# A change to a kernel

A Trainium2 kernel in Tile for eight cores. Each change is traced through the code before it is run; then its result is given, and at the end why.

## The inputs

From the reference program:

~~~python
D_MODEL = 1024
BATCH = 1
SEQ = 256
DEPTH = 2
CTX_LEN = 256
GRID_W = 64
HG_HEADS = 4
HG_DK = 128
HG_DV = 128
HG_WIDTH = HG_HEADS * HG_DK
POOL_WINDOWS = (2, 4, 8, 16)
POOL_GROUPS = len(POOL_WINDOWS)
POOL_WIDTH = 512
POOL_GD = POOL_WIDTH // POOL_GROUPS
D_FF = 2816
CHUNK = 64
N_MOD = 9
EPS = 1e-6
IN_SIZES = (HG_WIDTH, HG_WIDTH, HG_WIDTH, HG_HEADS * HG_DV, HG_HEADS * HG_DV, POOL_WIDTH, D_MODEL, D_MODEL)
IN_COLS = sum(IN_SIZES)
IN_SPLITS = tuple(int(s) for s in np.cumsum(IN_SIZES)[:-1])
kernel_name = 'hgrn2_pool_macaron_hybrid'
_drawn_inputs = setup_float32
def setup_float32(seed: int = 0) -> dict:
    key = jax.random.key(0)
    ks = jax.random.split(key, 19)
    nrm = lambda k, shape, s: jax.random.normal(k, shape, jnp.float32) * s
    return {
        'x': nrm(ks[0], (BATCH, SEQ, D_MODEL), 1.0),
        'c': nrm(ks[1], (BATCH, D_MODEL), 1.0),
        'ctx': nrm(ks[2], (BATCH, CTX_LEN, D_MODEL), 1.0),
        'c_ctx': nrm(ks[3], (D_MODEL,), 1.0),
        'ada_w': nrm(ks[4], (DEPTH, D_MODEL, N_MOD * D_MODEL), D_MODEL ** -0.5),
        'ada_b': nrm(ks[5], (DEPTH, N_MOD * D_MODEL), 0.02),
        'norm_w': 1.0 + nrm(ks[6], (DEPTH, 3, D_MODEL), 0.02),
        'ffn_wg': nrm(ks[7], (DEPTH, 2, D_MODEL, D_FF), D_MODEL ** -0.5),
        'ffn_wu': nrm(ks[8], (DEPTH, 2, D_MODEL, D_FF), D_MODEL ** -0.5),
        'ffn_wd': nrm(ks[9], (DEPTH, 2, D_FF, D_MODEL), D_FF ** -0.5),
        'w_in': nrm(ks[10], (DEPTH, D_MODEL, IN_COLS), D_MODEL ** -0.5),
        'lower_bounds': nrm(ks[11], (2, DEPTH, HG_WIDTH), 0.5),
        'hg_norm_w': 1.0 + nrm(ks[12], (DEPTH, HG_HEADS * HG_DV), 0.02),
        'pool_w': nrm(ks[13], (DEPTH, POOL_GROUPS, POOL_GD, POOL_GD), POOL_GD ** -0.5),
        'pool_scale': 1.0 + nrm(ks[14], (DEPTH, POOL_WIDTH), 0.02),
        'w_branch_a': nrm(ks[15], (DEPTH, HG_HEADS * HG_DV, D_MODEL), (HG_HEADS * HG_DV) ** -0.5),
        'w_branch_b': nrm(ks[16], (DEPTH, POOL_WIDTH, D_MODEL), POOL_WIDTH ** -0.5),
        'w_out': nrm(ks[17], (DEPTH, D_MODEL, D_MODEL), D_MODEL ** -0.5),
        'final_norm_w': 1.0 + nrm(ks[18], (D_MODEL,), 0.02),
    }
def setup_float32(seed=0):
    import zlib
    import numpy as np
    out = dict(_drawn_inputs(seed))
    spreads = {}
    factors = {'ctx': 5.795,
     'c_ctx': 4.887,
     'norm_w': 2.801,
     'lower_bounds': 8.0,
     'hg_norm_w': 8.0,
     'pool_scale': 6.244,
     'final_norm_w': 2.903}
    for name, (base, spread) in spreads.items():
        noise = np.random.default_rng([zlib.crc32(name.encode()), seed]).standard_normal(out[name].shape)
        drawn = base * np.exp(spread * noise) if base else spread * noise
        out[name] = __import__('jax').numpy.asarray(drawn.astype(out[name].dtype))
    for name, factor in factors.items():
        out[name] = (out[name] * factor).astype(out[name].dtype)
    return out
def setup_inputs():
    return {k: jnp.asarray(v).astype(jnp.bfloat16) for k, v in setup_float32(0).items()}
~~~

## The kernel

This version passes the check below.

~~~python
import heapq
import numpy as np
import ml_dtypes
import concourse.bass as bass
from concourse import mybir
BF = mybir.dt.bfloat16
F32 = mybir.dt.float32
I32 = mybir.dt.int32
AF = mybir.ActivationFunctionType
OP = mybir.AluOpType
CORES = ("core_a", "core_b", "hbm")
EPS = 1e-6
NT = 256
FFS = (128, 128, 96)
WINDOWS = (2, 4, 8, 16)
def input_shard_spec():
    return {
        "x": (None, CORES, None),
        "ctx": (None, CORES, None),
        "ffn_wg": (None, None, None, CORES),
        "ffn_wu": (None, None, None, CORES),
        "ffn_wd": (None, None, CORES, None),
        "w_branch_a": (None, None, CORES),
        "w_branch_b": (None, None, CORES),
        "w_out": (None, CORES, None),
    }
RS = (-0.6790247341842817, 2.85318260326312, 3.227890099941908, 2.189367514285346)
def _box(n, w):
    m = np.zeros((n, n))
    for i in range(n):
        lo, hi = max(i - w // 2, 0), min(i + w - w // 2, n)
        m[i, lo:hi] = 1.0 / (hi - lo)
    return m
def _mix_tables():
    out = np.zeros((8, 2, 128, 2, NT), np.float32)
    for r in range(8):
        for s in range(2):
            if r % 2 == 0:
                m = np.eye(NT)
            else:
                w = WINDOWS[r // 2]
                p = _box(NT, w) if s == 0 else np.kron(_box(4, w), _box(64, w))
                m = (p - np.eye(NT)).T
            out[r, s] = m.reshape(2, 128, NT).transpose(1, 0, 2)
    return out.reshape(8, 2, 128, 2 * NT).astype(ml_dtypes.bfloat16)
def _const_table():
    eye = np.eye(128)
    s = np.arange(128)
    masks = [eye]
    for b in (1, 2, 4, 8, 16, 32):
        c = np.arange(64)
        pair = c // b
        masks.append(((s[:, None] // b) == (2 * pair)[None, :]).astype(np.float64))
    eps = np.zeros((128, 144))
    eps[:, 128:] = np.tile(np.eye(16), (8, 1))
    for i, n in enumerate((1024, 128)):
        rest = np.float64(np.float32(EPS)) * n
        for r in range(3):
            eps[r, 64 * i:64 * i + 64] = np.float64(ml_dtypes.bfloat16(rest))
            rest -= eps[r, 64 * i]
    cols = [eye, np.full((128, 128), 1.0 / 1024), eps, np.full((128, 128), 1.0 / 128)] + masks
    return np.concatenate(cols, axis=1).astype(ml_dtypes.bfloat16)
class Op:
    __slots__ = ("i", "eng", "dur", "fn", "preds", "succs", "prio", "left", "ready", "start", "end", "inst", "tag", "gate", "group", "cols", "usesj", "fixed", "wait", "rel", "name")
    def __init__(self, i, eng, dur, fn, tag):
        self.i, self.eng, self.dur, self.fn, self.tag = i, eng, dur, fn, tag
        self.preds, self.succs = {}, []
        self.inst = None
        self.gate = None
class Program:
    LAT = {
        ("PE", "PE"): 0, ("PE", "DVE"): 196, ("PE", "ACT"): 197,
        ("DVE", "PE"): 149, ("DVE", "DVE"): 127, ("DVE", "ACT"): 150, ("DVE", "POOL"): 150,
        ("ACT", "PE"): 174, ("ACT", "DVE"): 175, ("ACT", "ACT"): 170,
        ("POOL", "DMA"): 340, ("SP", "DMA"): 1100, ("PE", "POOL"): 264, ("ACT", "POOL"): 199,
    }
    def __init__(self):
        self.ops = []
        self.track = {}
        self.group = (0, 0)
        self.loads = []
        self.sources = []
    @staticmethod
    def span(ap):
        if isinstance(ap, tuple):
            return ap
        name = ap.tensor.name
        try:
            dims = [list(d) for d in ap.ap]
            pstride = dims[0][0]
            off = int(ap.offset) % pstride if pstride else int(ap.offset)
            lo = hi = off
            for st, n in dims[1:]:
                if st >= 0:
                    hi += st * (n - 1)
                else:
                    lo += st * (n - 1)
            p0 = int(ap.offset) // pstride if pstride else 0
            return (name, lo, hi + 1, p0, p0 + dims[0][1])
        except Exception:
            return (name, 0, 1 << 30, 0, 128)
    def add(self, eng, dur, fn, reads, writes, tag=""):
        op = Op(len(self.ops), eng, dur, fn, tag)
        op.group, op.cols = self.group, 256.0 if tag == "mmu" else 0.0
        self.ops.append(op)
        def pred(p, raw):
            if p is op:
                return
            if p.eng == eng:
                lat = self.LAT.get((eng, eng), 100) if raw else 0
            else:
                lat = self.LAT.get((p.eng, eng), 180 if p.eng != "DMA" else (330 if p.tag == "send" else 950))
            op.preds[p] = max(op.preds.get(p, 0), lat)
        op.usesj = {self.span(a)[0] for a in reads + writes if self.span(a)[0].startswith("bank")}
        for a, wr in [(a, False) for a in reads] + [(a, True) for a in writes]:
            name, lo, hi, p0, p1 = self.span(a)
            bank = name.startswith("bank")
            if bank:
                lo, hi, p0, p1 = 0, 1 << 30, 0, 128
            lst = self.track.setdefault(name, [])
            for l2, h2, q0, q1, o2, w2 in lst:
                if l2 < hi and lo < h2 and q0 < p1 and p0 < q1 and (wr or w2 or (bank and o2.eng != eng)):
                    pred(o2, w2 or bank)
            if wr:
                lst[:] = [e for e in lst if not (lo <= e[0] and e[1] <= hi and p0 <= e[2] and e[3] <= p1)]
            lst.append((lo, hi, p0, p1, op, wr))
        return op
    def prepare(self, pace, rel):
        seen = set()
        for o in self.ops:
            o.succs = [x for x in o.fixed] if o.fixed else []
        for i, (o, d, g) in enumerate(self.loads):
            n = pace[g]
            o.wait = None
            if i >= n:
                o.wait = self.loads[i - n][0]
                self.loads[i - n][1].succs.append((o, 900))
            o.rel = None
            if g not in seen and rel[g] >= 0:
                o.rel = self.sources[rel[g]]
                o.rel.succs.append((o, 200))
            seen.add(g)
        for o in reversed(self.ops):
            o.prio = o.dur + max((lat + q.prio for q, lat in o.succs if q.i > o.i), default=0)
    def schedule(self, bias):
        ops = self.ops
        engs = ("ACT", "DMA", "DVE", "PE", "POOL", "SP")
        free = {e: 0.0 for e in engs}
        pend = {e: [] for e in engs}
        avail = {e: [] for e in engs}
        key = [0.0] * len(ops)
        for o in ops:
            o.left = len(o.preds) + (o.wait is not None) + (o.rel is not None)
            o.ready = 0.0
            key[o.i] = -o.prio - bias.get(o.group, 0.0)
            if not o.left:
                heapq.heappush(pend[o.eng], (0.0, o.i))
        done, end = 0, 0.0
        while done < len(ops):
            best = None
            for e in engs:
                if avail[e]:
                    t = free[e]
                elif pend[e]:
                    t = free[e] if free[e] > pend[e][0][0] else pend[e][0][0]
                else:
                    continue
                if best is None or t < best[0]:
                    best = (t, e)
            if best is None:
                return 1e12
            t, e = best
            pe, av = pend[e], avail[e]
            while pe and pe[0][0] <= t:
                r, i = heapq.heappop(pe)
                heapq.heappush(av, (r if e == "DMA" else key[i], i))
            _, i = heapq.heappop(av)
            o = ops[i]
            dur = o.dur
            if e == "PE":
                dur *= 16 / 13 if t > 15000 else 2.0
            o.start, o.end = t, t + dur
            free[e] = o.end
            if o.end > end:
                end = o.end
            done += 1
            for q, lat in o.succs:
                q.left -= 1
                r = o.end + lat
                if r > q.ready:
                    q.ready = r
                if not q.left:
                    heapq.heappush(pend[q.eng], (q.ready, q.i))
        return end
    def search(self, groups, seed=1, rounds=700):
        for o in self.ops:
            o.fixed, o.wait, o.rel = [], None, None
        for o in self.ops:
            for p, lat in o.preds.items():
                p.fixed.append((o, lat))
        rng = np.random.default_rng(seed)
        nl = 1 + max(g for _, _, g in self.loads)
        def run(x):
            self.prepare(x[1], x[2])
            return self.schedule(x[0])
        best = None
        for b0 in (0.0, 4000.0, 8000.0, 12000.0, 20000.0):
            for early, mid in ((5, 3), (4, 4), (3, 2)):
                pace = ([early] * 6 + [mid] * 4 + [2] * nl)[:nl]
                rel = ([-1] * 3 + [0, 1] + [-1] * 5 + [self.hold] * nl)[:nl]
                x = ({g: (b0 if g[1] == 0 else 0.0) for g in groups}, pace, rel)
                e = run(x)
                if best is None or e < best[0]:
                    best = (e, x)
        for k in range(rounds):
            bias, pace, rel = dict(best[1][0]), list(best[1][1]), list(best[1][2])
            if k % 3 == 0:
                g = rng.integers(nl)
                if rng.random() < 0.4:
                    pace[g] = int(rng.integers(1, 6))
                else:
                    rel[g] = int(rng.integers(-1, len(self.sources) * 2 // 3))
            else:
                for g in groups:
                    if rng.random() < 0.15:
                        bias[g] = bias[g] + float(rng.normal()) * 5000.0
            e = run((bias, pace, rel))
            if e < best[0]:
                best = (e, (bias, pace, rel))
        end = run(best[1])
        self.order = sorted(self.ops, key=lambda o: (o.start, o.i))
        return end
    def fill(self, banks):
        dead = {}
        for b in banks:
            acc = [o for o in self.order if b in o.usesj]
            sp, lo = [], 0.0
            for i, o in enumerate(acc):
                lo = max(lo, o.end)
                n = acc[i + 1] if i + 1 < len(acc) else None
                if n is None:
                    sp.append((lo, 1e12))
                elif n.eng == "PE" and o.eng != "PE" and n.start > lo and not any(
                        q.i < n.i and q.start >= n.start for q in acc[i + 1:]):
                    sp.append((lo, n.start))
            dead[b] = sp
        out, last = [], 0.0
        for o in self.order:
            if o.eng == "PE":
                g = o.start - last
                if g > 500.0 and last > 4000.0:
                    n = int((g - 300.0) / 131.0 * 0.75)
                    for b in banks:
                        if any(x + 50.0 <= last + 1.0 and o.start <= y for x, y in dead[b]):
                            out += [(last + 1.0 + 0.001 * k, b) for k in range(n)]
                            break
                last = max(last, o.end)
        return out
def _n(ap):
    n = 1
    for d in ap.shape[1:]:
        n *= d
    return n
def kernel(tc, ins, outs):
    nc = tc.nc
    G = [list(range(8))]
    pid = nc.partition_id()
    dirn = pid % 2
    head = pid // 2
    ctab = nc.inline_tensor(_const_table(), "ctab")
    mtab = nc.inline_tensor(_mix_tables(), "mtab")
    sel = np.zeros((8, 128, 2), np.float32)
    sel[0::2, :, 0] = 1.0
    sel[1::2, :, 1] = 1.0
    stab = nc.inline_tensor(sel, "stab")
    pg = Program()
    groups = [(0, 0)]
    def grp(s):
        pg.group = (len(groups), s)
        groups.append(pg.group)
    def is_ps(ap):
        return ap.tensor.name.startswith("bank")
    def mm(out, lhsT, rhs, start, stop):
        n = _n(rhs)
        o = pg.add("PE", max(25, n * 0.4167 + 2),
               lambda: nc.tensor.matmul(out, lhsT=lhsT, rhs=rhs, start=start, stop=stop, skip_group_check=True),
               [lhsT, rhs], [out], "mm")
        o.cols = n * lhsT.shape[0] / 128.0
    def act(out, in_, func, scale=1.0, bias=0.0):
        n = _n(in_)
        rd = [in_] + [a for a in (scale, bias) if not isinstance(a, float)]
        kw = {}
        if not isinstance(bias, float) or bias != 0.0:
            kw["bias"] = bias
        pg.add("ACT", 52 + 0.83 * n + (94 if len(rd) > 1 else 0) + (0 if is_ps(in_) else 42),
               lambda: nc.scalar.activation(out, in_, func, scale=scale, **kw), rd, [out], "act")
    def acopy(out, in_):
        pg.add("ACT", 52 + 0.83 * _n(in_) + (0 if is_ps(in_) else 42), lambda: nc.scalar.copy(out, in_), [in_], [out], "acopy")
    def vcopy(out, in_):
        n = _n(in_)
        f = 1.04 if is_ps(in_) else (0.26 if in_.dtype == BF else 0.52)
        pg.add("DVE", 67 + f * n, lambda: nc.vector.tensor_copy(out, in_), [in_], [out], "vcopy")
    def tt(out, a, b, op):
        pg.add("DVE", 67 + 1.04 * _n(out), lambda: nc.vector.tensor_tensor(out, a, b, op), [a, b], [out], "tt")
    def ts(out, in_, s1, s2, op0, op1=None):
        n = _n(out)
        rd = [in_] + [a for a in (s1, s2) if a is not None and not isinstance(a, float)]
        d = 67 + (1.04 if is_ps(in_) else 0.52) * n + 58 * (len(rd) - 1)
        def go():
            if op1 is None:
                return nc.vector.tensor_scalar(out, in_, s1, s2, op0)
            return nc.vector.tensor_scalar(out, in_, s1, s2, op0, op1)
        pg.add("DVE", d, go, rd, [out], "ts")
    def stt(out, a, s, b, op0, op1):
        n = _n(out)
        rd = [a, b] + ([] if isinstance(s, float) else [s])
        pg.add("DVE", 67 + 1.04 * n + 58 * (len(rd) - 2),
               lambda: nc.vector.scalar_tensor_tensor(out, a, s, b, op0, op1), rd, [out], "stt")
    def ptt(out, a, b, op):
        pg.add("POOL", 190 + 1.45 * _n(out), lambda: nc.gpsimd.tensor_tensor(out, a, b, op), [a, b], [out], "ptt")
    loads = pg.loads
    lgrp = [0]
    def load(out, in_, nbytes, eff=1.0):
        def go():
            i = nc.sync.dma_start(out=out, in_=in_)
            for w in (o.wait, o.rel):
                if w is not None:
                    tc.add_manual_dep(
                        i.ins, w.inst.ins.name,
                        mybir.DependencyInfo(mybir.DependencyClass.Sync, mybir.DependencyReason.DATA),
                        reason="pace loads")
            return i
        o = pg.add("SP", 400, go, [], [out], "load")
        d = pg.add("DMA", nbytes / 330.0 / eff, None, [], [out], "load")
        d.preds[o] = 1100
        if loads:
            o.preds[loads[-1][0]] = 0
        loads.append((o, d, lgrp[0]))
    def exchange(dst, src, nbytes, kw):
        sm = next(sems)
        def go():
            n = cc.remote_dma_broadcast_einops(dst, src, remote_sem=sm, **kw)
            cc.wait_inc(sm, n, acquire=[dst])
        o = pg.add("POOL", 60, go, [src], [dst], "send")
        d = pg.add("DMA", nbytes * 8 / 352.0, None, [src], [dst], "send")
        d.name = dst.tensor.name
        d.preds[o] = 340
        pg.sources.append(max((p for p in o.preds if p.eng in ("DVE", "ACT")), key=lambda p: p.i))
    def gather(dst, src):
        exchange(dst, src, src.shape[0] * _n(src) * (4 if src.dtype == F32 else 2), dict(repeat="R p f -> S p R f"))
    def a2a(dst, src):
        exchange(dst, src, src.shape[0] * _n(src) * 2 // 8, dict(rearrange="R p S f -> S p R f"))
    from contextlib import ExitStack
    with ExitStack() as es:
        cp = es.enter_context(tc.sbuf_pool(name="cp", bufs=1))
        pp = es.enter_context(tc.psum_pool(name="pp", bufs=1))
        bank = [[pp.tile([128, 512], F32, name=f"bank{s}{b}") for b in range(4)] for s in range(2)]
        tiles = {}
        def T_(name, shape, dt=F32):
            if name not in tiles:
                tiles[name] = cp.tile(list(shape), dt, name=name)
            return tiles[name]
        con = T_("con", [128, 1040], BF)
        ident = con[:, 0:128]
        ones_d = con[:, 128:256]
        eps_d = con[0:3, 256:320]
        eps_h = con[0:3, 320:384]
        own16 = con[:, 384:400]
        ones_h = con[:, 400:528]
        mask0 = con[:, 528:784]
        mask1 = con[:, 784:1040]
        xin = T_("xin", [64, 1024], BF)
        rows = T_("rows", [128, 128], BF)
        rowb = T_("rowb", [72, 2, 128], BF)
        row2 = T_("row2", [20, 128], BF)
        selt = T_("selt", [128, 2])
        pw = T_("pw", [128, 2, 128], BF)
        mixm = T_("mixm", [128, 2, 512], BF)
        def small(eng, out, in_, dur):
            q = {"SP": nc.sync, "ACT": nc.scalar, "POOL": nc.gpsimd}[eng]
            o = pg.add(eng, 60 if eng != "POOL" else 1000, lambda q=q: q.dma_start(out=out, in_=in_), [], [out], "small")
            d = pg.add("DMA", dur, None, [], [out], "small")
            d.preds[o] = 1600
        load(con[:, 0:400], ctab[:, 0:400], 102400)
        load(rows[0:8, :], ins["c"][0].rearrange("(a p) -> a p", p=128), 4000)
        load(rows[8:16, :], ins["c_ctx"][:].rearrange("(a p) -> a p", p=128), 4000)
        load(rows[16:64, :], ins["norm_w"][:, :, :].rearrange("l i (a p) -> (l i a) p", p=128), 22000)
        small("POOL", row2[0:8, :], ins["hg_norm_w"][:, :].rearrange("l (h p) -> (l h) p", p=128), 11)
        small("POOL", row2[8:10, :],
              ins["lower_bounds"].rearrange("d l n -> l d n")[:, bass.ds(dirn, 1), bass.ds(head * 128, 128)]
              .rearrange("l d n -> l (d n)"), 3)
        small("POOL", row2[10:12, :], ins["pool_scale"][:, bass.ds(head * 128, 128)], 3)
        small("POOL", row2[12:20, :], ins["final_norm_w"][:].rearrange("(a p) -> a p", p=128), 11)
        small("POOL", selt[:], stab[bass.ds(pid, 1)].rearrange("o p n -> (o p) n"), 56)
        ada_t = T_("ada", [128, 4, 8, 256], BF)
        ada8 = T_("ada8", [128, 8, 128], BF)
        wgu, wdt, win, wab, wout = {}, {}, {}, {}, {}
        def load_ada(l, part):
            lgrp[0] += 1
            src = ins["ada_w"][l].rearrange("(k p) n -> p k n", p=128)
            for kp in ((0,), (1, 2), (3,))[part]:
                for h in range(2):
                    load(ada_t[:, kp, 4 * h:4 * h + 4, :],
                         src[:, 4 * h:4 * h + 4, bass.ds(pid * 256 + 2048 * kp, 256)], 512 * 256 * 2)
            if part == 2:
                load(ada8[:], src[:, :, bass.ds(pid * 128 + 8192, 128)], 1024 * 128 * 2, 0.5)
        def load_ffn(l, i):
            lgrp[0] += 1
            sl = "00" if (l, i) == (1, 1) else f"{l}{i}"
            a = T_(f"wgu{sl}", [128, 2, 8, 352], BF)
            d = T_(f"wd{sl}", [128, 3, 1024], BF)
            wgu[l, i], wdt[l, i] = a, d
            for q, nm in enumerate(("ffn_wg", "ffn_wu")):
                src = ins[nm][l, i].rearrange("(k p) n -> p k n", p=128)
                for hf in range(2):
                    load(a[:, q, 4 * hf:4 * hf + 4, :], src[:, 4 * hf:4 * hf + 4, :], 512 * 352 * 2)
            sd = ins["ffn_wd"][l, i]
            lgrp[0] += 1
            for f in range(2):
                load(d[:, f, :], sd[128 * f:128 * f + 128, :], 128 * 2048)
            load(d[0:96, 2, :], sd[256:352, :], 96 * 2048)
        def load_win(l):
            lgrp[0] += 1
            t = T_("win", [128, 6, 8, 128], BF)
            win[l] = t
            src = ins["w_in"][l].rearrange("(k p) n -> p k n", p=128)
            offs = (head * 128, 512 + dirn * 512 + head * 128, 1536 + head * 128,
                    2048 + dirn * 512 + head * 128, 3072 + pid * 128, 4096 + pid * 128)
            for b in (1, 0, 2, 3, 4, 5):
                for h in range(2):
                    load(t[:, b, 4 * h:4 * h + 4, :],
                         src[:, 4 * h:4 * h + 4, bass.ds(offs[b], 128)], 512 * 256, 0.5)
                if l == 0 and b == 3:
                    load(pw[:], ins["pool_w"][:, bass.ds(head, 1)].rearrange("l g c d -> c (l g) d"), 65536, 0.5)
                    load(mixm[:], mtab[bass.ds(pid, 1)].rearrange("o s p n -> p (o s) n"), 262144)
        def load_out(l):
            lgrp[0] += 1
            t = T_(f"wab{l}", [128, 2, 4, 128], BF)
            o = T_(f"wout{l}", [128, 1024], BF)
            wab[l], wout[l] = t, o
            load(t[:, 0], ins["w_branch_a"][l].rearrange("(h p) n -> p h n", p=128), 512 * 256, 0.5)
            load(t[:, 1], ins["w_branch_b"][l].rearrange("(h p) n -> p h n", p=128), 512 * 256, 0.5)
            load(o[:], ins["w_out"][l], 128 * 2048)
        load_ada(0, 0)
        load(xin[0:32, :], ins["ctx"][0], 65536)
        load(xin[32:64, :], ins["x"][0], 65536)
        load(rowb[:], ins["ada_b"][:, :].rearrange("l (m p) -> m l p", p=128), 67000)
        load_ffn(0, 0)
        load_ada(0, 1)
        load(con[:, 400:1040], ctab[:, 400:1040], 163840)
        load_win(0)
        load_out(0)
        load_ada(0, 2)
        load_ffn(0, 1)
        ub = [T_(f"ub{s}", [128, 2, 2, 8, 128], BF) for s in range(2)]
        yb = [T_(f"yb{s}", [128, 2, 1024], BF) for s in range(2)]
        ob = [T_(f"ob{s}", [128, 8, 64], BF) for s in range(2)]
        apb = [T_(f"apb{s}", [128, 2, 8, 128], BF) for s in range(2)]
        mb = [T_("mb0", [128, 8, 4]), T_("mb1", [128, 8, 8]), T_("mb2", [128, 8, 6]), T_("mb3", [128, 8, 18])]
        fb = ada_t[0:32].rearrange("p a k n -> p (a k n)").rearrange("p (r n) -> p r n", r=8)
        shared = ([u[:] for u in ub] + [y[:] for y in yb] + [o[:] for o in ob] + [a[:] for a in apb]
                  + [m[:] for m in mb] + [fb])
        class Sems:
            n = 0
            def __next__(self):
                self.n += 1
                return self.n - 1
        sems = Sems()
        class CC:
            real = None
            def remote_dma_broadcast_einops(self, dst, src, remote_sem, **kw):
                return self.real.remote_dma_broadcast_einops(dst, src, remote_sem=self.real.sems[remote_sem], **kw)
            def wait_inc(self, sm, n, acquire):
                self.real.wait_inc(self.real.sems[sm], n, acquire=acquire)
        cc = CC()
        vps = bank[0][2]
        vec = T_("vec", [128, 84])
        mm(vps[:, 0:64], rows[0:64, :], ident[0:64, 0:64], True, True)
        vcopy(vec[:, 0:64], vps[:, 0:64])
        vbp = bank[0][1]
        for l in range(2):
            mm(vbp[:, 128 * l:128 * l + 72], rowb[:, l, :], ident[0:72, 0:72], True, True)
        mm(vbp[:, 256:276], row2[0:20, :], ident[0:20, 0:20], True, True)
        vecb = T_("vecb", [128, 2, 72])
        vcopy(vecb[:], vbp[:, 0:256].rearrange("p (l n) -> p l n", l=2)[:, :, 0:72])
        vcopy(vec[:, 64:84], vbp[:, 256:276])
        sg = T_("sg", [128, 16])
        sc = T_("sc", [128, 8, 2], BF)
        act(sc[:, :, 1], vec[:, 0:8], AF.Silu)
        act(sc[:, :, 0], vec[:, 8:16], AF.Silu)
        hT = [T_(f"h{s}", [128, 2, 8, 16]) for s in range(2)]
        xps = bank[1][0]
        for c in range(8):
            mm(xps[:, 64 * c:64 * c + 64], xin[:, 128 * c:128 * c + 128], ident[0:64, 0:64], True, True)
        for s in range(2):
            for hf in range(2):
                o = 32 * s + 16 * hf
                vcopy(hT[s][:, hf], xps[:].rearrange("p (c t) -> p c t", t=64)[:, :, o:o + 16])
        mods = [T_(f"mods{l}", [128, 2, 72]) for l in range(2)]
        wsc = T_("wsc", [128, 2, 2, 3, 8])
        def mod_part(l, chunks, buf, tag):
            grp(2)
            n = len(chunks)
            mp = bank[0][2]
            for j, ch in enumerate(chunks):
                for k in range(8):
                    mm(mp[:, 2 * j:2 * j + 2], (ada_t[:, ch // 2, k, 128 * (ch % 2):128 * (ch % 2) + 128] if ch < 8 else ada8[:, k, :]), sc[:, k, :], k == 0, k == 7)
            ms = T_(f"ms{l}{tag}", [128, 18])
            vcopy(ms[:, 0:2 * n], mp[:, 0:2 * n])
            gather(buf[:], ms[:, 0:2 * n])
            v = buf[:].rearrange("p r (j s) -> p s r j", s=2)
            for j, ch in enumerate(chunks):
                if ch % 2 == 1:
                    continue
                w = 1 if ch == 8 else 2
                base = 8 * ch
                if w == 2:
                    o = mods[l][:, :, base:base + 16].rearrange("p s (r j) -> p s r j", j=2)
                    b = vecb[:, l, base:base + 16].rearrange("p (r j) -> p r j", j=2)
                    for s in range(2):
                        tt(o[:, s], v[:, s, :, j:j + 2], b, OP.add)
                else:
                    for s in range(2):
                        tt(mods[l][:, s, 64:72], v[:, s, :, j], vecb[:, l, 64:72], OP.add)
            if 0 in chunks:
                mk_wsc(l, 0)
            if 4 in chunks:
                mk_wsc(l, 1)
            if 7 in chunks:
                mk_wsc(l, 2)
            for k in (2, 5, 8):
                if k in chunks:
                    gsl = mods[l][:, :, 8 * k:8 * k + 8]
                    ts(gsl, gsl, 0.5, None, OP.mult)
        def mk_wsc(l, i):
            nw = vec[:, 16 + 24 * l + 8 * i:24 + 24 * l + 8 * i]
            for s in range(2):
                k = 3 * i + 1
                stt(wsc[:, l, s, i, :], mods[l][:, s, 8 * k:8 * k + 8], 1.0, nw, OP.add, OP.mult)
        def mod(l, s, k):
            return mods[l][:, s, 8 * k:8 * k + 8]
        def bc(ap, n=32):
            return ap.unsqueeze(2).broadcast_to([128, ap.shape[1], n])
        def rsqrt_mul(in_ps, n, s, pre):
            y = T_(f"rsy{s}", [128, 64])[:, 0:n]
            e = T_(f"rsx{s}", [128, 64])[:, 0:n]
            g = T_(f"rsg{s}", [128, 64])[:, 0:n]
            ts(y.bitcast(I32), in_ps.bitcast(I32), -0.5, 1597463007.0, OP.mult, OP.add)
            pre(y)
            tt(g, in_ps, y, OP.mult)
            stt(e, g, RS[0], y, OP.mult, OP.mult)
            stt(g, e, RS[1], e, OP.add, OP.mult)
            stt(g, g, RS[2], e, OP.add, OP.mult)
            return g
        def normed(s, hf, w, out):
            hw = T_(f"hw{s}{hf}", [128, 8, 16])
            z = T_(f"hz{s}{hf}", [128, 8, 16])
            ptt(hw[:], hT[s][:, hf], bc(w, 16), OP.mult)
            sq = T_(f"sq{s}{hf}", [128, 8, 16], BF)
            act(sq[:], hT[s][:, hf], AF.Square)
            st = bank[s][3 - hf][:, 128:144]
            mm(st, ones_d[0:3, :], eps_d[:, 0:16], True, False)
            for c in range(8):
                mm(st, ones_d, sq[:, c, :], False, c == 7)
            def wide(a):
                return a.unsqueeze(1).broadcast_to([128, 8, 16])
            q = rsqrt_mul(st, 16, f"{s}{hf}", lambda y: ptt(z[:], hw[:], wide(y), OP.mult))
            stt(out, wide(q), RS[3], z[:], OP.add, OP.mult)
        def norm_send(l, s, i, hf):
            grp(s)
            us = T_(f"us{s}{hf}", [128, 8, 16], BF)
            un = T_(f"hw{s}{hf}", [128, 8, 16])
            normed(s, hf, wsc[:, l, s, i, :], un[:])
            tt(us[:], un[:], bc(mod(l, s, 3 * i), 16), OP.add)
            gather(ub[s][:, 0, hf], us[:].rearrange("p c t -> p (c t)"))
        def u_rhs(s, k):
            return ub[s][:, 0].rearrange("p h r (c t) -> p c r h t", t=16)[:, k]
        def y_phase(s, hf, emit, banks):
            ysend = T_(f"ys{s}{hf}", [128, 1024], BF)
            for q in range(2):
                yp = bank[s][banks[q]]
                emit(yp[:], 512 * q)
                (acopy if q == 0 else vcopy)(ysend[:, 512 * q:512 * q + 512], yp[:])
            exchange(yb[s][:, hf], ysend[:], 128 * 256, dict(rearrange="R (S t) n -> S (R t) n", sizes=dict(t=16)))
        def reduce(l, s, gk, hf):
            rp = bank[s][3 - hf][:, 0:128]
            for c in range(8):
                mm(rp[:, 16 * c:16 * c + 16], yb[s][:, hf, 128 * c:128 * c + 128], own16, True, True)
            g = T_(f"gr{s}{hf}", [128, 8, 16])
            tt(g[:], rp.rearrange("p (c t) -> p c t", t=16), bc(mod(l, s, gk), 16), OP.mult)
            tt(hT[s][:, hf], g[:], hT[s][:, hf], OP.add)
        def ffn(l, i, s, hf):
            grp(s)
            w, d = wgu[l, i], wdt[l, i]
            hid = T_(f"hid{s}{hf}", [128, 3, 128], BF)
            u = ub[s][:, 0, hf].rearrange("p r (c t) -> p r c t", t=16)
            for f, fs in enumerate(FFS):
                gu = bank[s][f]
                for q in range(2):
                    for k in range(8):
                        mm(gu[0:fs, 128 * q:128 * q + 128], w[:, q, k, 128 * f:128 * f + fs], u[:, :, k, :], k == 0, k == 7)
                sgt = T_(f"sgt{s}{f}", [128, 128])
                act(sgt[0:fs], gu[0:fs, 0:128], AF.Silu)
                tt(hid[0:fs, f, :], gu[0:fs, 128:256], sgt[0:fs], OP.mult)
            def emit(out, n):
                for f, fs in enumerate(FFS):
                    mm(out, hid[0:fs, f, :], d[0:fs, f, n:n + 512], f == 0, f == 2)
            y_phase(s, hf, emit, (0, 1))
        lbd = T_("lbd", [128, 2, 4])
        pg.add("DVE", 70, lambda: nc.vector.memset(lbd[:, 0, 0:2], 0.5), [], [lbd[:, 0, 0:2]], "ms")
        pg.add("DVE", 70, lambda: nc.vector.memset(lbd[:, 0, 2:3], -0.5), [], [lbd[:, 0, 2:3]], "ms")
        tt(lbd[:, 1, 3:4], vec[:, 73:74], vec[:, 72:73], OP.subtract)
        act(lbd[:, 0, 3:4], lbd[:, 1, 3:4], AF.Tanh, scale=0.5)
        ts(lbd[:, 1, 0:1], lbd[:, 0, 3:4], 0.25, 0.75, OP.mult, OP.add)
        ts(lbd[:, 1, 1:2], lbd[:, 0, 3:4], -0.25, 0.25, OP.mult, OP.add)
        ts(lbd[:, 1, 2:3], lbd[:, 0, 3:4], 0.25, -0.25, OP.mult, OP.add)
        psc = T_("psc", [128, 2])
        ts(psc[:], vec[:, 74:76], selt[:, 1:2], None, OP.mult)
        wx = T_("wx", [128, 2, 128], BF)
        wx0 = T_("wx0", [128, 128], BF)
        ts(wx0[:], ident, selt[:, 0:1], None, OP.mult)
        for l in range(2):
            stt(wx[:, l, :], pw[:, l, :], selt[:, 1:2], wx0[:], OP.mult, OP.add)
        state = {}
        def mixer_a(l, s, full):
            grp(s)
            W = win[l]
            b0, b1, b2, b3 = bank[s]
            u0 = ub[s][:, 0].rearrange("p h r (c t) -> p h r c t", t=16)
            u1 = ub[s][:, 1].rearrange("p h r (c t) -> p h r c t", t=16)
            for h in range(2):
                vcopy(u1[:, h], u0[:, 1 - h, ::-1, :, ::-1])
            def proj(out, blk, both):
                rd = (f"{ub[s][:].tensor.name}", 0, 1 << 30, 0, 128)
                for k in range(8):
                    lhsT = W[:, blk, k, :]
                    if both:
                        rhs = ub[s][:, bass.ds(dirn, 1)].rearrange("p o h r (c t) -> p (o h) r c t", t=16).rearrange("p h r c t -> p c r h t")[:, k]
                        pg.add("PE", 109, lambda out=out, lhsT=lhsT, rhs=rhs, k=k: nc.tensor.matmul(
                            out, lhsT=lhsT, rhs=rhs, start=(k == 0), stop=(k == 7), skip_group_check=True),
                            [lhsT, rd], [out], "mmu")
                    else:
                        mm(out, lhsT, u_rhs(s, k), k == 0, k == 7)
            for b in ((1, 0) if full else (1,)):
                proj(b0[:, 256 * b:256 * b + 256], b, True)
            th = T_(f"th{s}", [128, 256])
            act(th[:], b0[:, 256:512], AF.Tanh, scale=0.5)
            f = T_(f"f{s}", [128, 256])
            Kt = [T_(f"K{s}{i}", [128, 256], BF) for i in range(2)]
            Qt = [T_(f"Q{s}{i}", [128, 256], BF) for i in range(2)]
            K, Q = Kt[0], Qt[0]
            ts(f[:], th[:], lbd[:, l, 1:2], lbd[:, l, 0:1], OP.mult, OP.add)
            act(K[:], th[:], AF.Identity, scale=lbd[:, l, 2:3], bias=lbd[:, l, 1:2])
            if full:
                Q0 = T_(f"Qz{s}", [128, 256], BF)
                act(Q0[:], b0[:, 0:256], AF.Silu)
                tt(Q[:], Q0[:], f[:], OP.mult)
            proj(b1[:, 0:256], 2, True)
            vt = T_(f"vt{s}", [128, 256], BF)
            acopy(vt[:], b1[:, 0:256])
            for j in range(2):
                mm(b1[:, 256 + 128 * j:384 + 128 * j], vt[:, 128 * j:128 * j + 128], ident, True, True)
            v = T_(f"v{s}", [128, 2, 128], BF)
            acopy(v[:].rearrange("p j d -> p (j d)"), b1[:, 256:512])
            A0p, A1p, A2p = b2, b3, b0
            if full:
                for j in range(2):
                    mm(A0p[:, 256 * j:256 * j + 128], K[:, 128 * j:128 * j + 128], Q0[:, 128 * j:128 * j + 128], True, True)
            if not full:
                suf = T_("suf", [128, 256])
                pg.add("DVE", 582, lambda: nc.vector.tensor_tensor_scan(
                    suf[:, ::-1], f[:, ::-1], f[:, ::-1], 1.0, OP.mult, OP.bypass), [f[:]], [suf[:]], "scan")
                tt(K[:, 0:255], K[:, 0:255], suf[:, 1:256], OP.mult)
            TT = f
            for li, B in enumerate((1, 2, 4, 8, 16, 32, 64, 128) if full else ()):
                npair = 128 // B
                if full:
                    for j in range(2):
                        Kj = K[:, 128 * j:128 * j + 128]
                        Qj = Q[:, 128 * j:128 * j + 128]
                        if B <= 32:
                            Qr = Qj.rearrange("p (n two b) -> p n two b", two=2, b=B)[:, :, 1, :]
                            dst = (A0p[:, 256 * j + 128 + 64 * li:256 * j + 192 + 64 * li] if li < 2
                                   else A1p[:, 256 * j + 64 * (li - 2):256 * j + 64 * (li - 1)])
                            mm(dst, Kj, Qr, True, True)
                        elif B == 64:
                            mm(A2p[0:64, 64 * j:64 * j + 64], Kj[:, 0:64], Qj[:, 64:128], True, True)
                        elif j == 0:
                            mm(A2p[:, 128:256], K[:, 0:128], Q[:, 128:256], True, True)
                Tv = TT[:].rearrange("p (n two) -> p n two", two=2)
                def halves(t):
                    h = t[:].rearrange("p (n two b) -> p n two b", two=2, b=B)
                    return h[:, :, 0, :], h[:, :, 1, :]
                nK, nQ = (Kt[(li + 1) % 2], Qt[(li + 1) % 2]) if full else (K, Q)
                kl, kr = halves(K)
                ql, qr = halves(Q)
                if B < 128 or s == 0:
                    tt(halves(nK)[0], kl, bc(Tv[:, :, 1], B), OP.mult)
                    if full:
                        acopy(halves(nK)[1], kr)
                if full and (B < 128 or s == 1):
                    ptt(halves(nQ)[1], qr, bc(Tv[:, :, 0], B), OP.mult)
                    acopy(halves(nQ)[0], ql)
                K, Q = nK, nQ
                if B < 128:
                    nT = T_(f"T{s}{B}", [128, max(npair, 2)])
                    tt(nT[:, 0:npair], Tv[:, :, 0], Tv[:, :, 1], OP.mult)
                    TT = nT
            sgab = osend = None
            if full:
                proj(b1[:, 0:256], 3, False)
                xs = T_(f"xs{s}", [128, 256], BF)
                acopy(xs[:], b1[:, 0:256])
                for j in range(2):
                    mm(b1[:, 256 + 128 * j:384 + 128 * j], xs[:, 128 * j:128 * j + 128], wx[:, l, :], True, True)
                xw = T_(f"xw{s}", [128, 256], BF)
                acopy(xw[:], b1[:, 256:512])
                for j in range(2):
                    mm(b1[:, 0:256], xw[:, 128 * j:128 * j + 128], mixm[:, s, 256 * j:256 * j + 256], j == 0, j == 1)
                sr = T_(f"sr{s}", [128, 256])
                act(sr[:], b1[:, 0:256], AF.Silu, scale=selt[:, 0:1])
                osend = T_(f"os{s}", [128, 8, 64], BF)
                stt(osend[:, :, 32:64], b1[:, 0:256].rearrange("p (s t) -> p s t", t=32), psc[:, l:l + 1],
                    sr[:].rearrange("p (s t) -> p s t", t=32), OP.mult, OP.add)
                for b in range(2):
                    proj(b1[:, 256 * b:256 * b + 256], 4 + b, False)
                sgab = T_(f"sgab{s}", [128, 512])
                act(sgab[:], b1[:], AF.Tanh, scale=0.5)
                A0 = T_(f"A0{s}", [128, 2, 256], BF)
                A1 = T_(f"A1{s}", [128, 2, 256], BF)
                A2 = T_(f"A2{s}", [128, 256], BF)
                tt(A0[:], A0p[:].rearrange("p (j n) -> p j n", j=2), mask0.unsqueeze(1).broadcast_to([128, 2, 256]), OP.mult)
                tt(A1[:], A1p[:].rearrange("p (j n) -> p j n", j=2), mask1.unsqueeze(1).broadcast_to([128, 2, 256]), OP.mult)
                acopy(A2[0:64, 0:128], A2p[0:64, 0:128])
                acopy(A2[:, 128:256], A2p[:, 128:256])
            if s == 0:
                for j in range(2):
                    mm(b0[:, 128 * j:128 * j + 128], K[:, 128 * j:128 * j + 128], ident, True, True)
                kt = T_("kt", [128, 2, 128], BF)
                acopy(kt[:], b0[:, 0:256].rearrange("p (j n) -> p j n", j=2))
                for j in range(2):
                    mm(b0[:, 256:384], kt[:, j, :], v[:, j, :], j == 0, j == 1)
                S = T_(f"S{l}", [128, 128], BF)
                acopy(S[:], b0[:, 256:384])
                state[l] = S
            if not full:
                return None
            oT = b1[:, 0:256]
            for j in range(2):
                oj = oT[:, 128 * j:128 * j + 128]
                mm(oj, v[:, j, :], A0[:, j, 0:128], j == 0, False)
                for li, B in enumerate((1, 2, 4, 8, 16, 32)):
                    src = A0[:, j, 128 + 64 * li:192 + 64 * li] if li < 2 else A1[:, j, 64 * (li - 2):64 * (li - 1)]
                    dst = oj.rearrange("p (n two b) -> p n two b", two=2, b=B)[:, :, 1, :]
                    mm(dst, v[:, j, :], src, False, False)
                mm(oj[:, 64:128], v[0:64, j, :], A2[0:64, 64 * j:64 * j + 64], False, False)
            mm(oT[:, 128:256], v[:, 0, :], A2[:, 128:256], False, s == 0)
            if s == 1:
                mm(oT, state[l][:], Q[:], False, True)
            ot = T_(f"ot{s}", [128, 256])
            act(ot[:], oT, AF.Copy, scale=selt[:, 0:1])
            stt(osend[:, :, 0:32], oT[:, ::-1].rearrange("p (s t) -> p s t", t=32), selt[:, 1:2],
                ot[:].rearrange("p (s t) -> p s t", t=32), OP.mult, OP.add)
            a2a(ob[s][:], osend[:])
            return sgab
        def mixer_n(l, s, hf):
            grp(s)
            O = ob[s][:].rearrange("p (h d) f -> p h d f", d=2)
            t0 = 16 * hf
            o = T_(f"oo{s}{hf}", [128, 4, 16])
            tt(o[:], O[:, :, 0, t0:t0 + 16], O[:, :, 1, t0:t0 + 16], OP.add)
            sq = T_(f"osq{s}{hf}", [128, 4, 16], BF)
            act(sq[:], o[:], AF.Square)
            st = bank[s][3 - hf][:, 0:64]
            mm(st, ones_h[0:3, :], eps_h, True, False)
            mm(st, ones_h, sq[:].rearrange("p h t -> p (h t)"), False, True)
            gh = T_(f"gh{s}{hf}", [128, 4, 16])
            ptt(gh[:], O[:, :, 0, 32 + t0:48 + t0], bc(vec[:, 64 + 4 * l:68 + 4 * l], 16), OP.mult)
            ptt(gh[:], gh[:], o[:], OP.mult)
            aps = T_(f"aps{s}{hf}", [128, 8, 16], BF)
            vcopy(aps[:, 4:8, :], O[:, :, 1, 32 + t0:48 + t0])
            def heads(a):
                return a.rearrange("p (h t) -> p h t", t=16)
            q = rsqrt_mul(st, 64, f"{s}{hf}", lambda y: ptt(gh[:], gh[:], heads(y), OP.mult))
            stt(aps[:, 0:4, :], heads(q), RS[3], gh[:], OP.add, OP.mult)
            gather(apb[s][:, hf], aps[:].rearrange("p c t -> p (c t)"))
        def mixer_o(l, s, sgab, hf):
            grp(s)
            P = bank[s][0][:, 0:256]
            AV = apb[s][:, hf].rearrange("p r (b h t) -> p r b h t", b=2, t=16)
            for b in range(2):
                for h in range(4):
                    mm(P[:, 128 * b:128 * b + 128], wab[l][:, b, h, :], AV[:, :, b, h, :], h == 0, h == 3)
            m2 = T_(f"m2{s}{hf}", [128, 2, 128])
            for b in range(2):
                sg = sgab[:, 256 * b:256 * b + 256].rearrange("p (r h t) -> p r h t", h=2, t=16)[:, :, hf, :]
                stt(m2[:, b].rearrange("p (r t) -> p r t", t=16), sg, 1.0,
                    P[:, 128 * b:128 * b + 128].rearrange("p (r t) -> p r t", t=16), OP.add, OP.mult)
            mg = T_(f"mg{s}{hf}", [128, 128], BF)
            tt(mg[:], m2[:, 0], m2[:, 1], OP.add)
            def emit(out, n):
                mm(out, mg[:], wout[l][:, n:n + 512], True, True)
            y_phase(s, hf, emit, (1, 0))
        H = (0, 1)
        mod_part(0, [0, 1], mb[0], "a")
        for s in range(2):
            for hf in H:
                norm_send(0, s, 0, hf)
        mod_part(0, [2, 3, 4, 5], mb[1], "b")
        for s in range(2):
            for hf in H:
                ffn(0, 0, s, hf)
            for hf in H:
                reduce(0, s, 2, hf)
                norm_send(0, s, 1, hf)
        mod_part(0, [6, 7, 8], mb[2], "c")
        load_ada(1, 0)
        load_ada(1, 1)
        load_ada(1, 2)
        load_ffn(1, 0)
        sg = [mixer_a(0, 0, True), None]
        pg.hold = len(pg.sources) - 1
        sg[1] = mixer_a(0, 1, True)
        load_win(1)
        load_out(1)
        load_ffn(1, 1)
        for s in range(2):
            for hf in H:
                mixer_n(0, s, hf)
            for hf in H:
                mixer_o(0, s, sg[s], hf)
            for hf in H:
                reduce(0, s, 5, hf)
                norm_send(0, s, 2, hf)
        for s in range(2):
            for hf in H:
                ffn(0, 1, s, hf)
            if s == 0:
                mod_part(1, list(range(9)), mb[3], "d")
            for hf in H:
                reduce(0, s, 8, hf)
                norm_send(1, s, 0, hf)
        for s in range(2):
            for hf in H:
                ffn(1, 0, s, hf)
            for hf in H:
                reduce(1, s, 2, hf)
                norm_send(1, s, 1, hf)
        mixer_a(1, 0, False)
        sg1 = mixer_a(1, 1, True)
        for hf in H:
            mixer_n(1, 1, hf)
        for hf in H:
            mixer_o(1, 1, sg1, hf)
        for hf in H:
            reduce(1, 1, 5, hf)
            norm_send(1, 1, 2, hf)
        for hf in H:
            ffn(1, 1, 1, hf)
        onb = T_("onb", [128, 8, 2, 16], BF)
        for hf in H:
            reduce(1, 1, 8, hf)
            grp(1)
            normed(1, hf, vec[:, 76:84], onb[:, :, hf, :])
        fo = T_("fo", [32, 1024], BF)
        for q in range(2):
            fp = bank[1][q]
            for c in range(4):
                mm(fp[0:32, 128 * c:128 * c + 128], onb[:, 4 * q + c].rearrange("p h t -> p (h t)"), ident, True, True)
            (acopy if q == 0 else vcopy)(fo[:, 512 * q:512 * q + 512], fp[0:32, :])
        gather(fb, fo[:])
        pg.add("SP", 400, lambda: nc.sync.dma_start(out=outs[0][0].rearrange("(r t) d -> t r d", t=32), in_=fb),
               [fb], [], "out")
        pg.search(groups)
        where = {t[:].tensor.name: t for bs in bank for t in bs}
        extra = pg.fill(list(where))
        def idle(b):
            nc.tensor.matmul(where[b][:, 0:256], lhsT=ident, rhs=con[:, 0:256], start=True, stop=True, skip_group_check=True)
        cc.real = es.enter_context(tc.collective(replica_groups=G, shared_outs=shared, sems=sems.n))
        E = mybir.EngineType
        es.enter_context(tc.manual_schedule(engines={E.PE, E.DVE, E.Activation, E.Pool, E.SP}))
        issue = sorted([(o.start, 0, o.i, o) for o in pg.order if o.fn is not None]
                       + [(t, 1, i, f) for i, (t, f) in enumerate(extra)], key=lambda x: x[:3])
        for _, k, _, o in issue:
            if k:
                idle(o)
            else:
                o.inst = o.fn()
~~~

## The check

Each version is built for the chip and then run in the instruction-level simulator with its race detector on. The run must end, and the outputs must be finite and agree with the reference within bounds. A version can fail by a data race, a semaphore race, a deadlock, NaN or inf, wrong values, a read of memory that it has not written, or a refusal by the build. The simulator fills memory that was never written with NaN and refuses most reads of bytes that still belong to an earlier tile. Tile gives a tile its slot at its first write; tiles of one tag take their slots in the order in which the code first writes them, while other ready work may be reordered; a deadlock over slots is found when the kernel is built.

## Change 1, to the kernel above

~~~diff
--- before.py
+++ after.py
@@ -178,7 +178,7 @@
             o = ops[i]
             dur = o.dur
             if e == "PE":
-                dur *= 16 / 13 if t > 15000 else 2.0
+                dur *= 16 / 13 if t > 7000 else 2.0
             o.start, o.end = t, t + dur
             free[e] = o.end
             if o.end > end:
@@ -235,6 +235,8 @@
         for b in banks:
             acc = [o for o in self.order if b in o.usesj]
             sp, lo = [], 0.0
+            if acc and acc[0].eng == "PE":
+                sp.append((-100.0, acc[0].start))
             for i, o in enumerate(acc):
                 lo = max(lo, o.end)
                 n = acc[i + 1] if i + 1 < len(acc) else None
@@ -248,8 +250,8 @@
         for o in self.order:
             if o.eng == "PE":
                 g = o.start - last
-                if g > 500.0 and last > 4000.0:
-                    n = int((g - 300.0) / 131.0 * 0.75)
+                if g > 500.0:
+                    n = int((g - 300.0) / (131.0 if last > 7000.0 else 213.0) * 0.75)
                     for b in banks:
                         if any(x + 50.0 <= last + 1.0 and o.start <= y for x, y in dead[b]):
                             out += [(last + 1.0 + 0.001 * k, b) for k in range(n)]
@@ -594,17 +596,28 @@
             w, d = wgu[l, i], wdt[l, i]
             hid = T_(f"hid{s}{hf}", [128, 3, 128], BF)
             u = ub[s][:, 0, hf].rearrange("p r (c t) -> p r c t", t=16)
-            for f, fs in enumerate(FFS):
+            fs = FFS[2]
+            gt = bank[s][2]
+            for k in range(8):
+                mm(gt[:, 0:2 * fs].rearrange("p (q n) -> p q n", q=2), u[:, :, k, :], w[:, :, k, 256:256 + fs], k == 0, k == 7)
+            sgt = T_(f"sgt{s}2", [128, fs])
+            act(sgt[:], gt[:, 0:fs], AF.Silu)
+            h2 = T_(f"h2{s}{hf}", [128, fs], BF)
+            tt(h2[:], gt[:, fs:2 * fs], sgt[:], OP.mult)
+            mm(gt[0:fs, 256:384], h2[:], ident, True, True)
+            acopy(hid[0:fs, 2, :], gt[0:fs, 256:384])
+            for f in range(2):
                 gu = bank[s][f]
                 for q in range(2):
                     for k in range(8):
-                        mm(gu[0:fs, 128 * q:128 * q + 128], w[:, q, k, 128 * f:128 * f + fs], u[:, :, k, :], k == 0, k == 7)
+                        mm(gu[:, 128 * q:128 * q + 128], w[:, q, k, 128 * f:128 * f + 128], u[:, :, k, :], k == 0, k == 7)
                 sgt = T_(f"sgt{s}{f}", [128, 128])
-                act(sgt[0:fs], gu[0:fs, 0:128], AF.Silu)
-                tt(hid[0:fs, f, :], gu[0:fs, 128:256], sgt[0:fs], OP.mult)
+                act(sgt[:], gu[:, 0:128], AF.Silu)
+                tt(hid[:, f, :], gu[:, 128:256], sgt[:], OP.mult)
             def emit(out, n):
-                for f, fs in enumerate(FFS):
-                    mm(out, hid[0:fs, f, :], d[0:fs, f, n:n + 512], f == 0, f == 2)
+                for f in (2, 0, 1):
+                    fs = FFS[f]
+                    mm(out, hid[0:fs, f, :], d[0:fs, f, n:n + 512], f == 2, f == 1)
             y_phase(s, hf, emit, (0, 1))
         lbd = T_("lbd", [128, 2, 4])
         pg.add("DVE", 70, lambda: nc.vector.memset(lbd[:, 0, 0:2], 0.5), [], [lbd[:, 0, 0:2]], "ms")
@@ -871,11 +884,13 @@
         gather(fb, fo[:])
         pg.add("SP", 400, lambda: nc.sync.dma_start(out=outs[0][0].rearrange("(r t) d -> t r d", t=32), in_=fb),
                [fb], [], "out")
+        warm = T_("warm", [128, 256], BF)
+        nc.vector.memset(warm[:], 0.0)
         pg.search(groups)
         where = {t[:].tensor.name: t for bs in bank for t in bs}
         extra = pg.fill(list(where))
         def idle(b):
-            nc.tensor.matmul(where[b][:, 0:256], lhsT=ident, rhs=con[:, 0:256], start=True, stop=True, skip_group_check=True)
+            nc.tensor.matmul(where[b][:, 0:256], lhsT=warm[:, 0:128], rhs=warm[:], start=True, stop=True, skip_group_check=True)
         cc.real = es.enter_context(tc.collective(replica_groups=G, shared_outs=shared, sems=sems.n))
         E = mybir.EngineType
         es.enter_context(tc.manual_schedule(engines={E.PE, E.DVE, E.Activation, E.Pool, E.SP}))
~~~

### Trace

1. Hunks in order.
   (a) `t > 7000` alters the PE duration model in `schedule`.
   (b) `fill` adds a span `(-100.0, acc[0].start)` for a bank whose first access is on PE.
   (c) `fill` drops `last > 4000.0` and divides by 213 when `last` is at most 7000.
   (d) `ffn` computes the 96-wide third slice token-major in `bank[s][2]`, transposes it back into columns 256:384, then does slices 0 and 1; `emit` runs in order 2, 0, 1. New tile `h2{s}{hf}`; `sgt{s}2` becomes [128, 96].
   (e) New tile `warm` [128, 256] bf16, cleared by VectorE before `pg.search`.
   (f) `idle` reads `warm` in place of `ident` and `con`.

2. Hunk (a). Only `dur` changes. Each op is pushed when `q.left` is 0, with `q.ready` no earlier than the predecessor's `o.end + lat`. Sorting by `(start, i)` therefore still respects every predecessor. For a load, `o.wait` and `o.rel` count in `left`, so `w.inst` is set before `w.inst.ins.name` is read. An infeasible draw returns 1e12 and is rejected against any feasible one. A different search result reorders issue, identically on all eight cores.

3. Could the new order break a cross-core buffer reuse? A peer overwrites `ub[s][:, 0, hf]` only from a later `norm_send`. That follows its `reduce`, which needs this core's `ysend`, and `ysend` needs all three parts of `hid`. Slice 2 of `hid` is now reached from `u` through `gt`, `h2` and `acopy(hid[0:fs, 2, :], ...)`, so the read of `u` still precedes the send. For the mixer, `mixer_o` needs `sgab` and the gathered `apb`, both behind the projections. `yb[s][:, hf]` is rewritten by peers only after this core's next `us` of that half, which follows its `reduce`. The chain is by data, not by schedule.

4. Hunk (b). With `x = -100`, the test `x + 50.0 <= last + 1.0` is true from `last = 0`. The other half, `o.start <= y`, requires the PE op after the gap to start no later than the bank's first access. First trip: `last = 0` and the first PE op starts after the loads. For an illustrative start of 3000, n = int(2700/213*0.75) = 9 idle matmuls at 1.000 to 1.008, all sorted before `o`. The bank's first access is `o` itself or later. A later gap is the same with a larger `last`.

   Does a zero written there reach a result? Every first use of a bank opens with `start=True`: `vps`, `vbp`, `xps`, `st`, `gu`. The Trainium skill's PSUM page states that such a matmul clears the bits of the whole bank over the written quadrants and overwrites. Idle bits in columns 0:256 cannot turn a later group into an accumulation.

5. Could an idle matmul fall inside a live accumulation? Spans other than the first need a non-PE access followed by a PE access, with no lower-numbered op of that bank left after it. In the new `ffn`, bank 2 goes: 8 PE, Silu on ACT, `tt` on DVE, 1 PE, `acopy` on ACT. Between Silu and `tt` the next access is DVE, so there is no span. Between `tt` and the transpose matmul a span may open, and an idle writes 0:256 there. Columns 0:192 have both been read by then, and 256:384 is not yet written. Between the transpose and `acopy` the preceding op is PE, so there is no span. In banks 0 and 1 the spans follow `tt`, after both halves are read, or the copy in `y_phase`, after the output is read. This closes.

6. Hunk (d), shapes. `u[:, :, k, :]` is [128, 8, 16], 128 stationary columns in order (r, t). The moving operand `w[:, :, k, 256:352]` is [128, 2, 96], 192 columns. The output view is [128, 2, 96] over `gt[:, 0:192]`, 768 bytes, inside one 2 KiB bank. Row index is the token, columns 0:96 the gate, 96:192 the up part. Silu reads `gt[:, 0:96]` and `tt` multiplies `gt[:, 96:192]` with `sgt`: one PSUM input, SBUF output.

   The transpose has `lhsT = h2` [128, 96] and `rhs = ident` [128, 128], so `gt[0:96, 256:384]` = h2ᵀ, feature by token in (r, t) order. `hid` had that column order before, because the moving operand was the same `u` slice. `h2` is bf16, and multiplying by an identity into fp32 and copying to bf16 rounds nothing further.

7. Is a stationary operand with two free dims accepted? The stationary step is 1 within 16 and 128 between groups, partitions on dim 0. The skill's SBUF page describes an operand as one start address and step/count pairs, and reports a later-dim step on TensorE's stationary operand measured on trn2. The pattern is encodable. Whether a builder check demands a flat stationary operand is not shown; the first matmul of every `ffn` would meet it.

8. Accumulation in `emit`: f = 2 starts with 96 partitions, f = 0 continues, f = 1 stops, all into [128, 512]. `hid[0:96, 2, :]` and `d[0:96, 2, :]` are the only rows of the short slice read, and both are written. Output goes to banks 0 and 1 after their `tt` reads; `bank and o2.eng != eng` orders them in the plan, and the kernel's tile dependencies order them at run time.

9. Weights. The span of `w[:, :, k, 256:352]` covers from q = 0 to q = 1, wider than the bytes read, so `track` adds predecessors and loses none. The reload of slot `00` for (1, 1) sees these reads as earlier accesses.

10. Hunks (e) and (f). `nc.vector.memset(warm[:], 0.0)` is emitted when that line runs, before any `idle` call, and covers all 256 columns. `warm[:, 0:128]` and `warm[:]` are [128, 128] and [128, 256], output [128, 256] fp32. It is the only compute emitted outside `manual_schedule`; it has no input and nothing it could wait on, so no cycle forms. Tile tracks the write to `warm` before the PE read.

11. Space, in bytes per partition with 32-byte padding.
    - Constants, small inputs and `mixm`: 7744. `ada` and `ada8`: 18432. Three `wgu`: 33792. Three `wd`: 18432. `win`: 12288. `wab` and `wout`: 8192. Running total 98880.
    - `ub` 16384, `yb` 8192, `ob` 2048, `apb` 8192, `mb` 1152: 134848.
    - Vectors, `h`, `mods`, `wsc`, `ms`: 4992. `rs*` 3072. `hw` and `hz` 4096. `sq` and `us` 2048. `ys` 8192. `gr` 2048. `hid` and `sgt` 6144. `lbd`, `psc`, `wx`, `wx0` 832: 166272.
    - Mixer tiles 2 × 15392: 197056. `suf`, `kt`, `S`: 199104. `mixer_n` 3584, `m2` and `mg` 5120, `onb` 512, `fo` 2048: 210368.
    - The change adds 768 for four `h2` and 512 for `warm`, and `sgt{s}2` gives back 256: 211392. The skill's figure is about 208 KiB, about 212,800, leaving about 1,400. It fits, narrowly.

12. PSUM collisions: on bank 2 ACT and DVE read in turn because `tt` needs `sgt`; the transpose waits on both, and `acopy` waits on the transpose. Early idles touch only banks no other engine has touched yet.

13. Weighing. No ordering, value or initialisation fault was found. Residual risks are a builder check on the two-dim stationary operand and the margin of about 1,400 bytes; neither is shown to fail. The riskiest new access is an early idle matmul writing a bank ahead of its first use, closed by `o.start <= y` with `y = acc[0].start` and by the opening `start=True`. The forecast is that the version passes.

Verdict before the run: it passes the check (chance of passing: 83 in 100).

### Result

The version was refused by the build.

~~~text
AssertionError: matmul: the stationary operand (lhsT) lowers to [[4096, 128], [128, 8], [1, 16]], which must be a [K, M] pattern with exactly one free dimension (got 3 dims including the partition dim); slice or rearrange lhsT so its free dims merge (the compiler back end: "RHS AP can only have one free dimension")
~~~

## Trying a fix

Step 7 left this check open: `u[:, :, k, :]` lowers to `[128, 8], [1, 16]`, which cannot merge since 16 differs from 128. A repair must supply 128 adjacent columns per `k`. `ub[s][:, 1, hf]`, idle outside the mixer, holds that copy without spending step 11's margin of about 1,400 bytes.

~~~diff
--- before.py
+++ after.py
@@ -599,6 +599,8 @@
             fs = FFS[2]
             gt = bank[s][2]
+            uk = ub[s][:, 1, hf]
+            vcopy(uk.rearrange("p c (r t) -> p c r t", t=16), u.rearrange("p r c t -> p c r t"))
             for k in range(8):
-                mm(gt[:, 0:2 * fs].rearrange("p (q n) -> p q n", q=2), u[:, :, k, :], w[:, :, k, 256:256 + fs], k == 0, k == 7)
+                mm(gt[:, 0:2 * fs].rearrange("p (q n) -> p q n", q=2), uk[:, k, :], w[:, :, k, 256:256 + fs], k == 0, k == 7)
             sgt = T_(f"sgt{s}2", [128, fs])
             act(sgt[:], gt[:, 0:fs], AF.Silu)
~~~

Each `uk[:, k, :]` is one run of 128 elements in (r, t) order, so the stationary operand has one free dimension and the values stay the same. No tile is added. Peers write only index 0 of `ub`, and the copy precedes the send that lets them rewrite it; the mixer rewrites index 1 before reading. Remaining risks are the early idle matmuls and the narrow space total, neither of which the first build reached a verdict on. Chance of passing: 84 in 100.

The patched version passed the check.

The pass confirms that the builder takes `uk[:, k, :]` as `lhsT`, that the early idle matmuls do no harm in the check, and that the tiles fit; the patched version was not run on a chip. The patch cures the fault for the check and keeps the change whole, at the price of a VectorE copy ahead of each short slice. "128 adjacent columns" asks too much: one constant step would do. No hunk was tested alone.

## Why change 1 failed

The deciding rule is the builder's, and it comes from the message: for a matmul without a `perf_mode`, as here, a stationary operand is accepted only when its free dims lower to one. The measured stationary reads that step 7 cites do not set this limit aside. Before the change the same `u` slice was the moving operand, and the weight slice, one contiguous run, was `lhsT`.

On a chip. The build refuses this version, so no program exists and nothing reaches a chip.

The trace in hindsight. What proved false is the forecast in step 13 and the verdict; step 7 fell short of settling the point. It asked the right question and gave the right steps, then argued "The pattern is encodable" from measured stationary reads and left the builder's rule open; step 13 counted it as a residual risk. What an operand can encode says nothing of what a builder accepts for `lhsT`. The printed code gave a strong hint: the multi-dim matmul inputs of the kernel before the change (among them `u_rhs`, `u[:, :, k, :]`, `AV[:, :, b, h, :]`, `Qr`) stand as `rhs`, while its `lhsT` operands have one free dim, such as `mg[:]`, or dims that merge, as in `onb[:, 4 * q + c].rearrange("p h t -> p (h t)")`.

Step 6 gives the shapes and the token order correctly, and the patched version keeps both.

Step 5 is too narrow where it says that every span but the first needs a non-PE access followed by a PE access: `fill` also adds `sp.append((lo, 1e12))` after a bank's last access. No later planned op uses that bank, so nothing turns on it here.

Step 11's conclusion that the tiles fit was put to the test: the patched version adds no tile and keeps `h2` and `warm`, and the build accepts it. No message prints the total itself.

To carry over. When a change swaps matmul operands so that a sliced or rearranged view becomes `lhsT`, write out its steps and counts and check that the free dims merge into one; a view that is accepted as the moving operand may be refused as the stationary one.
